# A change to a kernel

A Trainium2 kernel in raw Bass. Each change is traced through the code before it is run; then its result is given, and at the end why.

## The inputs

From the reference program:

~~~python
D_MODEL = 1024
BATCH = 1
SEQ = 1024
DEPTH = 1
DEC_BATCH = 8
DEC_SEQ = 8
PAST_LEN = 8192
PAGE_SIZE = 128
CONV_DIM = D_MODEL // 2
CONV_W = 3
GLA_HEADS = 4
GLA_DK = D_MODEL // 2
GLA_DV = D_MODEL
GLA_HEAD_K = GLA_DK // GLA_HEADS
GLA_HEAD_V = GLA_DV // GLA_HEADS
GLA_GATE_RANK = 16
GLA_GATE_TAU = 16.0
GLA_CHUNK = 16
PEER_HEADS = 8
PEER_NKEYS = 128
PEER_EXPERTS = PEER_NKEYS * PEER_NKEYS
PEER_QDIM = 256
PEER_HALF = PEER_QDIM // 2
PEER_TOPK = 16
PEER_BLOCK = 128
N_MOD = 6
EPS = 1e-6
IN_SIZES = (CONV_DIM, CONV_DIM, CONV_DIM, GLA_DK, GLA_DK, GLA_DV, GLA_DV, D_MODEL, D_MODEL, GLA_GATE_RANK)
W_IN_COLS = sum(IN_SIZES)
kernel_name = "hybrid_conv_gla_peer_decoder_step"
_drawn_inputs = setup_inputs
def setup_inputs(seed: int = 0) -> dict:
    key = jax.random.key(seed)
    ks = jax.random.split(key, 26)
    def nrm(k, shape, scale):
        return jax.random.normal(k, shape, jnp.float32) * scale
    def gain(k, width):
        return 1.0 + nrm(k, (DEPTH, width), 0.05)
    return {
        'x_prompt': nrm(ks[0], (BATCH, SEQ, D_MODEL), 1.0),
        'x_sample': nrm(ks[1], (DEC_BATCH, DEC_SEQ, D_MODEL), 1.0),
        'c_prompt': nrm(ks[2], (BATCH, D_MODEL), 1.0),
        'c_sample': nrm(ks[3], (DEC_BATCH, D_MODEL), 1.0),
        'state_conv': nrm(ks[4], (DEPTH, DEC_BATCH, CONV_W - 1, CONV_DIM), 1.0),
        'state_gla': nrm(ks[5], (DEPTH, DEC_BATCH, GLA_HEADS, GLA_HEAD_K, GLA_HEAD_V), 1.0),
        'norm_mix_pre': gain(ks[6], D_MODEL),
        'norm_mix_post': gain(ks[7], D_MODEL),
        'norm_ffn_pre': gain(ks[8], D_MODEL),
        'norm_ffn_post': gain(ks[9], D_MODEL),
        'w_ada': nrm(ks[10], (DEPTH, D_MODEL, N_MOD * D_MODEL), 0.5 * D_MODEL ** -0.5),
        'b_ada': nrm(ks[11], (DEPTH, N_MOD * D_MODEL), 0.02),
        'w_in': nrm(ks[12], (DEPTH, D_MODEL, W_IN_COLS), D_MODEL ** -0.5),
        'conv_w': nrm(ks[13], (DEPTH, CONV_W, CONV_DIM), CONV_W ** -0.5),
        'conv_b': nrm(ks[14], (DEPTH, CONV_DIM), 0.02),
        'w_alpha': nrm(ks[15], (DEPTH, GLA_GATE_RANK, GLA_DK), GLA_GATE_RANK ** -0.5),
        'b_alpha': nrm(ks[16], (DEPTH, GLA_DK), 0.1),
        'gla_norm_w': gain(ks[17], GLA_DV),
        'w_proj_a': nrm(ks[18], (DEPTH, CONV_DIM, D_MODEL), CONV_DIM ** -0.5),
        'w_proj_b': nrm(ks[19], (DEPTH, GLA_DV, D_MODEL), GLA_DV ** -0.5),
        'w_out': nrm(ks[20], (DEPTH, D_MODEL, D_MODEL), D_MODEL ** -0.5),
        'peer_wq': nrm(ks[21], (DEPTH, D_MODEL, PEER_HEADS * PEER_QDIM), D_MODEL ** -0.5),
        'peer_subkeys': nrm(ks[22], (DEPTH, PEER_HEADS, 2, PEER_NKEYS, PEER_HALF), PEER_HALF ** -0.5),
        'peer_u': nrm(ks[23], (DEPTH, PEER_EXPERTS, D_MODEL), D_MODEL ** -0.5),
        'peer_v': nrm(ks[24], (DEPTH, PEER_EXPERTS, D_MODEL), PEER_HEADS ** -0.5),
    }
def setup_inputs(seed=0):
    import zlib
    import numpy as np
    out = dict(_drawn_inputs(seed))
    spreads = {}
    factors = {'norm_ffn_post': 3.907, 'conv_b': 2.772}
    for name, (base, spread) in spreads.items():
        noise = np.random.default_rng([zlib.crc32(name.encode()), seed]).standard_normal(out[name].shape)
        drawn = base * np.exp(spread * noise) if base else spread * noise
        out[name] = __import__('jax').numpy.asarray(drawn.astype(out[name].dtype))
    for name, factor in factors.items():
        out[name] = (out[name] * factor).astype(out[name].dtype)
    return out
~~~

## The kernel

This version passes the check below. Parts that the changes do not touch are left out, as marked.

~~~python
import numpy as np
import concourse.bass as bass
from concourse import mybir
from concourse.alu_op_type import AluOpType as ALU
from contextlib import ExitStack
F32 = mybir.dt.float32
F32R = mybir.dt.float32r
BF16 = mybir.dt.bfloat16
U32 = mybir.dt.uint32
ACT = mybir.ActivationFunctionType
AX = mybir.AxisListType
P = 128
D = 1024
KD = D // P
SEQ = 1024
NSEQ, LSEQ = 8, 8
T = SEQ + NSEQ * LSEQ
NC = 1 + NSEQ
NT = -(-T // P)
TAIL = T - (NT - 1) * P
NST = NT - 1 + NSEQ
# ... lines 22 to 24 left out
H, DK, DV = 4, 128, 256
RANK = 16
TAU = 16.0
LV = 7
PH, NK, TOPK = 8, 128, 16
# ... lines 30 to 51 left out
def chunk_masks():
    sums = np.zeros((2, LV + 2, P, P), np.float32)
    pairs = np.zeros((2, LV + 1, P, P), np.float32)
    j, i = np.arange(P)[:, None], np.arange(P)[None, :]
    for kind, (n, size) in enumerate([(P, P), (TAIL, LSEQ)]):
# ... lines 57 to 65 left out
        sums[kind, LV] = ok & (j >= start) & (j <= i)
        sums[kind, LV + 1] = ok & (j > i) & (j < start + size)
        pairs[kind, LV] = ok & (i == j)
# ... lines 69 to 80 left out
    def sb(self, name, shape, dt=F32):
        return self.tensors.enter_context(self.nc.sbuf_tensor(f"{self.name}_{name}", shape, dt))
# ... lines 83 to 89 left out
def project3(nc, banks, w_hi, w_lo, rhs_hi, rhs_lo, nk):
    for bank, (t0, n) in zip(banks, TB):
        for k in range(nk):
            hi, lo = rhs_hi[:, k, t0:t0 + n], rhs_lo[:, k, t0:t0 + n]
# ... lines 94 to 97 left out
def split(nc, pool, hi, lo, raw, high, low, count):
    nc.gpsimd.tensor_copy(hi, raw).then_inc(high, 1)
    pool.wait_ge(high, count)
    nc.gpsimd.tensor_tensor(lo, raw, hi.bitcast(F32), ALU.subtract).then_inc(low, 1)
# ... lines 102 to 115 left out
def norm_roots(nc, act, s, banks, root, eps, width=D, base=0):
    for bank, (t0, n) in zip(banks, TB):
        nc.scalar.activation(root[:, t0:t0 + n], bank[:, 0:n], ACT.Ln, bias=eps[:, 0:1],
                             scale=1.0 / width).then_inc(s["logged"], 1)
    act.wait_ge(s["logged"], base + len(TB))
    nc.scalar.activation(root[:, :], root[:, :], ACT.Exp, scale=-0.5).then_inc(s["rooted"], 1)
def norm_sems(sc, tag=""):
    return {n: sc.sem(tag + n) for n in ("squared", "summed", "logged", "rooted")}
def modulate(nc, step, out, src, rstd, tmp, gain, shift, done):
    for k in range(KD):
# ... lines 126 to 133 left out
        nc.vector.tensor_tensor(otail, tail, per_sequence(shift[:, k, 1:NC]), ALU.add).then_inc(done, 1)
def residual(nc, step, x, m, rstd, tmp, gain, done):
    for k in range(KD):
# ... lines 137 to 141 left out
        step(nc.vector.scalar_tensor_tensor(out=x[:, k, 0:SEQ], in0=tmp[:, 0:SEQ], scalar=gain[:, k, 0:1],
                                            in1=x[:, k, 0:SEQ], op0=ALU.mult, op1=ALU.add))
        nc.vector.tensor_tensor(x[:, k, SEQ:T], x[:, k, SEQ:T], tmp[:, SEQ:T], ALU.add).then_inc(done, 1)
def condition_phase(nc, A, G):
    with Scope(nc, "cond") as sc:
        WN = 512
        NL = 6 * D // WN
        NBUF = 3
# ... lines 150 to 161 left out
        small_in, x_in, w_in = sc.sem("small_in"), sc.sem("x_in"), [sc.sem(f"w_in{b}") for b in range(NBUF)]
        sig, silu, w_used, r_out, t_mm, mod_out, own, ready, done, high, low = (sc.sem(n) for n in (
            "sig silu w_used r_out t_mm mod_out own ready done high low").split())
        ns = norm_sems(sc)
        PS = G["PS"]
# ... lines 167 to 169 left out
        def _(sp):
            for dst, src in ((c, A["cond"]), (bias, A["ada_bias"]), (gains, A["gains"])):
                sp.dma_start(dst[:], src).then_inc(small_in, 16)
# ... lines 173 to 190 left out
        def _(act):
            act.wait_ge(small_in, 48)
            nc.scalar.activation(sc_c[:], c[:], ACT.Sigmoid).then_inc(sig, 1)
            for n in range(NL):
                act.wait_ge(w_used, n + 1)
                if n >= 2:
                    act.wait_ge(t_mm, n - 1)
                nc.scalar.activation(rows_mod[:, n % 2, :], PS[0:NC, n % 2, 0:WN], ACT.Copy).then_inc(r_out, 1)
# ... lines 199 to 203 left out
            for k in range(KD):
                act.wait_ge(done, k + 1)
                nc.scalar.activation(h_hi[:, k, :], x[:, k, :], ACT.Copy).then_inc(high, 1)
        @block.tensor
        def _(pe):
            pe.wait_ge(ready, 6)
            pe.wait_ge(silu, 1)
            def transposes(n):
# ... lines 212 to 217 left out
                last.then_inc(t_mm, 1)
# ... lines 219 to 231 left out
        def _(dve):
            step = Steps(dve, own)
            dve.wait_ge(sig, 1)
            nc.vector.tensor_tensor(sc_c[:], sc_c[:], c[:], ALU.mult).then_inc(silu, 1)
            dve.wait_ge(small_in, 48)
            for n in range(NL):
                dve.wait_ge(t_mm, n + 1)
                nc.vector.tensor_tensor(mod[:, n * NF:(n + 1) * NF, :],
                                        PS[:, 2 + n % 2, 0:NF * NC].rearrange("p (b c) -> p b c", c=NC),
                                        bias[:, n * NF:(n + 1) * NF][:, :, None].broadcast_to([P, NF, NC]),
                                        ALU.add).then_inc(mod_out, 1)
            dve.wait_ge(mod_out, NL)
            for n, (shift, scale, gate) in enumerate(((0, 1, 2), (3, 4, 5))):
                seg = lambda q: mod[:, q * KD:(q + 1) * KD, :]
                g = lambda q: gains[:, q, :][:, :, None].broadcast_to([P, KD, NC])
                step(nc.vector.scalar_tensor_tensor(out=G["gain"][:, n], in0=seg(scale), scalar=1.0, in1=g(2 * n),
                                                    op0=ALU.add, op1=ALU.mult))
                step(nc.vector.tensor_tensor(G["gate"][:, n], seg(gate), g(2 * n + 1), ALU.mult))
                step(nc.vector.tensor_copy(G["shift"][:, n], seg(shift)))
            dve.wait_ge(ns["rooted"], 1)
            modulate(nc, step, x, x, root, tmp, G["gain"][:, 0], G["shift"][:, 0], done)
            for k in range(KD):
                dve.wait_ge(high, k + 1)
                nc.vector.tensor_tensor(h_lo[:, k, :], x[:, k, :], h_hi[:, k, :].bitcast(F32), ALU.subtract)
def heads_phase(nc, A, G):
    with Scope(nc, "gla") as sc:
        NW = 6
        NSLOT = 4
        SLOT = (0, 1, 2, 3, 0, 1)
# ... lines 261 to 287 stand in the diff
        sg = v[:].rearrange("p t e -> p (t e)")[:, 0:2 * T].rearrange("p (e t) -> p e t", e=2)
        flat = soft[:].rearrange("p t d -> p (t d)")[:, 0:T]
# ... lines 290 to 296 stand in the diff
        bank = lambda b: PS[:, b]
        tiles = [(t, rows(t), 0 if t < NT - 1 else 1) for t in range(NT)]
        assert NT % 2
        @block.sync
        def _(sp):
# ... lines 302 to 309 stand in the diff
                sp.dma_start(w[:, b % 2], A["w_heads"][i, b]).then_inc(w_in[b % 2], 16)
            for b in range(2):
                bring(0, b)
# ... lines 313 to 319 stand in the diff
                sp.dma_start(A["out_gla_s"][i], Ss[:]).then_inc(M["st_saved"], 16)
                sp.wait_ge(M["st_saved"], 32 * (i + 1))
                sp.sem_inc(M["st_free"], 1)
                sp.wait_ge(M["normed"], 2 * (i + 1))
                sp.dma_start(A["ob"][i], o[:]).then_inc(M["ob_saved"], 16)
            with sp.Fori(1, H) as i:
# ... lines 326 to 338 stand in the diff
        def _(pool):
            pool.wait_ge(M["small_in"], 128)
            split(nc, pool, lw_hi[:], lw_lo[:], w_low[:], M["lw_high"], M["lw_low"], 1)
            with pool.Fori(0, H) as i:
                for b in range(NW):
# ... lines 344 to 351 left out
                    split(nc, pool, w_hi[:, SLOT[b]], w_lo[:, SLOT[b]], w[:, b % 2], M["high"], M["low_part"], NW * i + b + 1)
        @block.tensor
        def _(pe):
# ... lines 355 to 357 left out
            for b, (t0, n) in enumerate(TB):
                for kk in range(KD):
                    hi, lo = h_hi[:, kk, t0:t0 + n], h_lo[:, kk, t0:t0 + n]
# ... lines 361 to 365 left out
            with pe.Fori(0, H) as i:
# ... lines 367 to 370 left out
                pe.wait_ge(M["rooted"], i + 1)
# ... lines 372 to 381 left out
                for t, n, _ in tiles:
                    if t >= 3:
                        pe.wait_ge(M["v_out"], NT * i + t - 2)
                    out = PS[0:n, 3 + t % 3, 0:DV]
                    for kk in range(KD):
                        hi, lo = h_hi[:, kk, t * P:t * P + n], h_lo[:, kk, t * P:t * P + n]
                        nc.tensor.matmul(out, hi, w_hi[:, 2:4, kk, :], start=(kk == 0), stop=False)
                        nc.tensor.matmul(out, hi, w_lo[:, 2:4, kk, :], start=False, stop=False)
                        last = nc.tensor.matmul(out, lo, w_hi[:, 2:4, kk, :], start=False, stop=(kk == KD - 1))
                    last.then_inc(M["v_mm"], 1)
                pe.wait_ge(M["z_abs"], 2 * i + 2)
                for b in range(2):
                    pe.wait_ge(M["low_part"], NW * i + 5 + b)
                    if b:
                        pe.wait_ge(M["v_out"], NT * i + NT)
                    for last in project3(nc, [bank(3 * b), bank(3 * b + 1), bank(3 * b + 2)], w_hi[:, b], w_lo[:, b],
# ... lines 398 to 461 stand in the diff
                    for e, src in enumerate((q, k)):
                        last = nc.tensor.matmul(PS[:, 3 + b, 0:n], G["ones"][:, :], src[:, t0:t0 + n],
                                                start=(e == 0), stop=(e == 1))
                last.then_inc(M["sums"], 1)
# ... lines 466 to 471 stand in the diff
                    nc.scalar.activation(q[:, t0:t0 + n], PS[:, b, 0:n], ACT.Copy,
                                         scale=float(DK) ** -0.5).then_inc(M["q_out"], 1)
                steps = Steps(act, M["act_own"], 4 * i)
                act.wait_ge(M["z_min"], 2 * i + 2)
                full = PS[:, 0:2, :].rearrange("p b (t d) -> p (b t) d", d=DK)
                nc.scalar.activation(soft[:, 0:NT - 1, :], full, ACT.Abs).then_inc(M["z_abs"], 1)
                nc.scalar.activation(soft[0:TAIL, NT - 1, :], PS[0:TAIL, 2, 0:DK], ACT.Abs).then_inc(M["z_abs"], 1)
                act.wait_ge(M["z_abs"], 2 * i + 2)
                for part in (soft[:, 0:NT - 1, :], soft[0:TAIL, NT - 1, :]):
                    steps(nc.scalar.activation(part, part, ACT.Exp, scale=-1.0))
                for n, part in ((P, soft[:, 0:NT - 1, :]), (TAIL, soft[0:TAIL, NT - 1, :])):
                    steps(nc.scalar.activation(part, part, ACT.Ln, bias=G["one"][0:n, 0:1]))
# ... lines 484 to 489 stand in the diff
                    nc.scalar.activation(r[:, b // 3, t0:t0 + n], PS[:, b, 0:n], ACT.Copy).then_inc(M["r_out"], 1)
# ... lines 491 to 514 stand in the diff
                act.wait_ge(M["sums"], i + 1)
                norm_roots(nc, act, {"logged": M["logged"], "rooted": M["rooted"]}, [bank(3), bank(4), bank(5)], flat,
                           G["eps"], DV, 3 * i)
                act.wait_ge(M["st_mm"], NST * (i + 1))
                nc.scalar.activation(sg, r[:], ACT.Sigmoid).then_inc(M["r_sig"], 1)
        @block.vector
        def _(dve):
            dve.wait_ge(M["small_in"], 128)
            nc.vector.memset(low[:, :], 1.0).then_inc(M["own"], 1)
            dve.wait_ge(M["own"], 1)
            dve.wait_ge(M["low_mm"], 1)
# ... lines 526 to 532 stand in the diff
                    dve.wait_ge(M["k_mm"], 3 * i + 1 + b)
# ... lines 534 to 593 stand in the diff
                dve.wait_ge(M["r_sig"], i + 1)
                for e in range(2):
# ... lines 596 to 601 stand in the diff
        self.n, self.used, self.sources = blocks, used, sources
        self.raw = sc.sb("w", [P, blocks, KD, P])
        self.hi, self.lo = sc.sb("w_hi", [P, blocks, KD, P], F32R), sc.sb("w_lo", [P, blocks, KD, P], F32R)
        self.high, self.low, self.passed = sc.sem("w_high"), sc.sem("w_low"), sc.sem("w_passed")
        self.landed = [sc.sem(f"w_in{b}") for b in range(blocks)]
    def bring(self, sp, steps):
        def step(i, later=True):
            for b, src in enumerate(self.sources):
                if later:
                    sp.wait_ge(self.low, self.n * (i - 1) + b + 1)
                nk = src(0).shape[1]
                sp.dma_start(self.raw[:, b, 0:nk], src(i)).then_inc(self.landed[b], 16)
        step(0, later=False)
        with sp.Fori(1, steps) as i:
            step(i)
    def split(self, nc, pool, steps):
        def step(i, later=True):
            for b, src in enumerate(self.sources):
                nk = src(0).shape[1]
                pool.wait_ge(self.landed[b], 16 * i + 16)
                if later:
                    sem, first, more = self.used(b)
                    pool.wait_ge(sem, more * (i - 1) + first)
                pool.sem_inc(self.passed, 1)
                split(nc, pool, self.hi[:, b, 0:nk], self.lo[:, b, 0:nk], self.raw[:, b, 0:nk], self.high, self.low,
                      self.n * i + b + 1)
        step(0, later=False)
        with pool.Fori(1, steps) as i:
            step(i)
# ... lines 631 to 633 left out
def split_inputs(nc, sc, tag, hi, lo, raw, source, chunks):
# ... lines 635 to 641 left out
    def highs(act):
        for k in range(chunks):
            act.wait_ge(landed[k % 2], 16 * (k // 2) + 16)
            nc.scalar.activation(hi[:, k, :], raw[:, k % 2, :], ACT.Copy).then_inc(high, 1)
    def lows(dve):
        for k in range(chunks):
            dve.wait_ge(high, k + 1)
            nc.vector.tensor_tensor(lo[:, k, :], raw[:, k % 2, :], hi[:, k, :].bitcast(F32), ALU.subtract).then_inc(low, 1)
    return fetch, highs, lows, low
def conv_phase(nc, A, G):
    with Scope(nc, "conv") as sc:
        NB = 6
        PS = G["PS"]
# ... lines 655 to 661 left out
        small_in, c_mm, h_mm, b_mm, c_out, u_out, b_out, conv_out, own, saved = (sc.sem(n) for n in (
# ... lines 663 to 668 left out
        def _(sp):
            for dst, src in ((taps, A["conv_w"]), (cbias, A["conv_b"]), (past, A["conv_state"])):
                sp.dma_start(dst[:], src).then_inc(small_in, 16)
# ... lines 672 to 681 left out
        def _(pe):
            with pe.Fori(0, CC // 2) as i:
                for n in range(NB):
                    c, kind = n // 3, n % 3
# ... lines 686 to 691 left out
                    for last in w.project(nc, pe, 2 * i + c, kind, sets(n), G["h_hi"], G["h_lo"]):
                        last.then_inc((c_mm, h_mm, b_mm)[kind], 1)
        @block.scalar
        def _(act):
            act.sem_inc(b_out, 3)
            with act.Fori(0, CC // 2) as i:
                for n in (0, 2, 3, 5):
# ... lines 699 to 704 left out
                    for b, (t0, m) in enumerate(TB):
                        act.wait_ge(mm, 6 * i + 3 * c + b + 1)
                        nc.scalar.activation(dst[:, t0:t0 + m], sets(n)[b][:, 0:m], ACT.Copy).then_inc(out, 1)
        @block.vector
        def _(dve):
            dve.sem_inc(u_out, 3)
            dve.sem_inc(conv_out, 1)
            dve.wait_ge(small_in, 48)
            step = Steps(dve, own)
            step(nc.vector.memset(up[:, 0:CW - 1], 0.0))
            with dve.Fori(0, CC // 2) as i:
                step = Steps(dve, own, 2 * OPS * i + 1)
                for c in range(2):
# ... lines 718 to 742 left out
                    nc.vector.tensor_tensor(a_in[:, ch].rearrange("p a t -> p (a t)"), y[:, :], bg[:, :],
                                            ALU.mult).then_inc(conv_out, 1)
                    dve.wait_ge(conv_out, 2 * i + c + 2)
                    assert step.n == OPS * (c + 1)
def gate_phase(nc, A, G):
    with Scope(nc, "side") as sc:
        PS = G["PS"]
        sig = sc.sb("sig", [P, 2, 2, T])
        mm, out, free = (sc.sem(n) for n in "mm out free".split())
# ... lines 752 to 788 left out
def merge_phase(nc, A, G):
    with Scope(nc, "merge") as sc:
        PS, merged = G["PS"], G["merged"]
# ... lines 792 to 795 left out
        parts = sc.sb("parts", [P, 2, T])
        mm, part, done = (sc.sem(n) for n in "mm part done".split())
# ... lines 798 to 826 left out
        def _(dve):
            dve.sem_inc(part, 6)
            lows(dve)
            with dve.Fori(0, KD) as i:
                dve.wait_ge(sig_in, 16 * i + 16)
                for n in range(2):
                    for b, (t0, m) in enumerate(TB):
                        dve.wait_ge(mm, 6 * i + 3 * n + b + 1)
                        nc.vector.tensor_tensor(parts[:, n, t0:t0 + m], sets(n)[b][:, 0:m], sig[:, n, t0:t0 + m],
                                                ALU.mult).then_inc(part, 1)
# ... lines 837 to 849 left out
        PS, merged = G["PS"], G["merged"]
# ... lines 851 to 926 left out
def keys_phase(nc, A, G):
    with Scope(nc, "keys") as sc:
        NB = 2
        PS = G["PS"]
# ... lines 931 to 941 left out
        sub_in, q_mm, q_out, s_mm, s_out, own, listed, passed, high, low, h_high, h_low, q_free, passed_pool = (sc.sem(n) for n in (
# ... lines 943 to 1034 left out
class Hidden:
    def __init__(self, sc, A, G, slots, banks, first):
        self.A, self.G, self.slots, self.banks, self.first, self.PS = A, G, slots, banks, first, G["PS"]
        self.u = sc.sb("u", [P, slots, KD, P])
        self.hi, self.lo = sc.sb("u_hi", [P, slots, KD, P], F32R), sc.sb("u_lo", [P, slots, KD, P], F32R)
        self.ge = sc.sb("ge", [P, slots, T])
        names = "u_in u_high u_low u_mm ge_out u_passed ge_free hid_saved".split()
        (_, self.high, self.low, self.mm, self.out, self.passed, self.free, _) = (sc.sem(n) for n in names)
        self.u_in = [sc.sem(f"u_in_{b}") for b in range(slots)]
        self.saved = [sc.sem(f"saved_{b}") for b in range(slots)]
    def bring(self, sp, n, slot, turn, reuse=True):
# ... lines 1046 to 1048 left out
    def split(self, nc, pool, n, slot, turn):
        pool.wait_ge(self.u_in[slot], 16 * turn + 16)
        pool.wait_ge(self.out, 3 * n + 3)
        pool.sem_inc(self.passed, 1)
        split(nc, pool, self.hi[:, slot], self.lo[:, slot], self.u[:, slot], self.high, self.low, n + 1)
    def multiply(self, nc, pe, n, slot, b):
# ... lines 1055 to 1059 left out
        for k in range(KD):
            hi, lo = h_hi[:, k, t0:t0 + m], h_lo[:, k, t0:t0 + m]
# ... lines 1062 to 1083 left out
def pick_phase(nc, A, G):
    with Scope(nc, "pick") as sc:
        PS = G["PS"]
        sums = sc.sb("sums", [P, PH, TOPK * TOPK])
# ... lines 1088 to 1094 left out
        own, t_mm, t_out, d_out, e_out, passed = (sc.sem(n) for n in "own t_mm t_out d_out e_out passed".split())
# ... lines 1096 to 1099 left out
        def tiles(eng, body):
# ... lines 1101 to 1122 left out
        def _(pool):
            def parts(i, chunks):
# ... lines 1125 to 1197 left out
def gates_phase(nc, A, G):
    with Scope(nc, "gates") as sc:
        PS, routeT = G["PS"], G["routeT"]
# ... lines 1201 to 1215 left out
        after = [units[len(units) * g // PER:len(units) * (g + 1) // PER] for g in range(PER)]
# ... lines 1217 to 1242 left out
        def _(pool):
            def parts(blk, b, last=False):
# ... lines 1245 to 1304 left out
def experts_phase(nc, A, G):
    with Scope(nc, "exp") as sc:
        PS, acc = G["PS"], G["acc"]
# ... lines 1308 to 1311 left out
        v_in, v_high, v_low, pr_out, w_high, w_low, v_mm, acc_out = (sc.sem(n) for n in (
# ... lines 1313 to 1343 left out
        def _(pe):
            def step(i, par, last_step):
                pe.wait_ge(w_low, NW * i + NW + 3)
                for m, (d, t0, n) in enumerate(v_tiles):
                    if m % len(TB) == 0:
                        pe.wait_ge(v_low, KD * i + d + 1)
                    pe.wait_ge(acc_out, NV * i + m + 1)
                    out = PS[:, m % NBANK, 0:n]
                    for c in range(CP):
                        hi, lo = w_hi[:, par, c, t0:t0 + n], w_lo[:, par, c, t0:t0 + n]
                        nc.tensor.matmul(out, v_hi[:, c, slices[d]], hi, start=(c == 0), stop=False)
                        nc.tensor.matmul(out, v_hi[:, c, slices[d]], lo, start=False, stop=False)
                        last = nc.tensor.matmul(out, v_lo[:, c, slices[d]], hi, start=False, stop=(c == CP - 1))
                    last.then_inc(v_mm, 1)
# ... lines 1358 to 1371 left out
            def step(i, par, last_step):
                if last_step:
                    return
                for d in range(KD):
                    for m in range(NW * d // KD, NW * (d + 1) // KD):
                        high_w(i + 1, m, 1 - par)
                    act.wait_ge(v_in, 16 * i + 32)
                    act.wait_ge(v_mm, NV * i + len(TB) * (d + 1))
                    high_v(d)
# ... lines 1381 to 1415 left out
            def step(i, par, last_step):
                dve.wait_ge(acc_out, NV * i + NBANK)
                for m, (d, t0, n) in enumerate(v_tiles):
                    if m % 2 == 0 and not last_step:
                        product(i + 1, m // 2)
                        if m:
                            low_w(i + 1, m // 2 - 1, 1 - par)
                    dve.wait_ge(v_mm, NV * i + m + 1)
                    nc.vector.tensor_tensor(acc[:, d, t0:t0 + n], acc[:, d, t0:t0 + n], PS[:, m % NBANK, 0:n],
                                            ALU.add).then_inc(acc_out, 1)
                if not last_step:
                    low_w(i + 1, NW - 1, 1 - par)
# ... lines 1428 to 1430 left out
        PS, acc = G["PS"], G["acc"]
# ... lines 1432 to 1461 left out
        G = {"PS": top.ps("PS", [P, 8, 512])}
# ... lines 1463 to 1494 left out
def arrange(i):
# ... lines 1496 to 1501 left out
    sums, pairs = chunk_masks()
    seq_rows = (np.arange(TAIL)[:, None] // LSEQ == np.arange(NSEQ)[None, :]).astype(np.float32)
# ... lines 1504 to 1534 left out
    arrays, A = {}, {}
    for name, a in arrange(inputs).items():
        arrays[f"in_{name}"] = a
        A[name] = nc.dram_tensor(f"in_{name}", a.shape, F32, kind="ExternalInput").ap()
    for name, shape in _OUTS.items():
        A[name] = nc.dram_tensor(name, shape, F32, kind="ExternalOutput").ap()
    for name, shape in _SCRATCH.items():
        A[name] = nc.dram_tensor(f"scratch_{name}", shape, F32, kind="Internal").ap()
# ... lines 1543 to 1550 left out
~~~

## The check

Each version is built for the chip and then run in the instruction-level simulator with its race detector on. The run must end, and the outputs must be finite and agree with the reference within bounds. A version can fail by a data race, a semaphore race, a deadlock, NaN or inf, wrong values, a read of memory that it has not written, or a refusal by the build. The simulator fills memory that was never written with NaN and refuses most reads of bytes that still belong to an earlier tile.

## Change 1, to the kernel above

~~~diff
--- before.py
+++ after.py
@@ -261,27 +261,31 @@
         h_hi, h_lo, PS = G["h_hi"], G["h_lo"], G["PS"]
         w = sc.sb("w", [P, 2, KD, P])
         w_hi, w_lo = sc.sb("w_hi", [P, NSLOT, KD, P], F32R), sc.sb("w_lo", [P, NSLOT, KD, P], F32R)
-        w_low = sc.sb("w_low", [P, KD, RANK])
         lw_hi, lw_lo = sc.sb("lw_hi", [P, KD, RANK], F32R), sc.sb("lw_lo", [P, KD, RANK], F32R)
         low = sc.sb("low", [RANK + 1, NT * P])
         w_alpha = sc.sb("w_alpha", [RANK + 1, H * DK])
         gnorm = sc.sb("gnorm", [P, 2 * H])
         q, k = sc.sb("q", [P, T]), sc.sb("k", [P, T])
         v = sc.sb("v", [P, NT, DV])
-        g = sc.sb("g", [P, NT, DK])
+        g_hi, g_lo = sc.sb("g_hi", [P, NT, DK], F32R), sc.sb("g_lo", [P, NT, DK], F32R)
         soft = sc.sb("soft", [P, NT, DK])
+        w_low = soft[:, 0, :].rearrange("p (k r) -> p k r", k=KD)
         r = sc.sb("r", [P, 2, T])
         o = sc.sb("o", [P, 2, T])
         E = sc.sb("E", [P, 2, LV + 2, P])
-        Q, K = sc.sb("Q", [P, LV, P]), sc.sb("K", [P, LV + 1, P])
-        Qc = sc.sb("Qc", [P, 2, P])
+        Qc = sc.sb("Qc", [P, 3, P])
+        decayed = sc.sb("decayed", [P, 4])
+        least = r[:].rearrange("p e t -> p (e t)")[:, 0:NT * DK].rearrange("p (t d) -> p t d", d=DK)
         sT = sc.sb("sT", [P, P])
         kT = sc.sb("kT", [P, P])
         seq_rows = sc.sb("seq_rows", [TAIL, NSEQ])
         S = sc.sb("S", [P, DV])
         Ss = sc.sb("Ss", [P, NSEQ, DV])
-        sums, pairs = sc.sb("sums", [P, LV + 2, P]), sc.sb("pairs", [P, LV + 1, P])
-        sums_s, pairs_s = sc.sb("sums_s", [TAIL, LV + 2, TAIL]), sc.sb("pairs_s", [TAIL, LV + 1, TAIL])
+        odd = Ss[:].rearrange("p s e -> p (s e)").rearrange("p (n l i) -> p n l i", n=2, i=P)
+        Q2 = (sc.sb("Q", [P, LV, P]), odd[:, 0, 0:LV])
+        K2 = (sc.sb("K", [P, LV + 1, P]), odd[:, 1, 0:LV + 1])
+        sums, pairs = sc.sb("sums", [P, LV + 2, P], F32R), sc.sb("pairs", [P, LV + 1, P])
+        sums_s, pairs_s = sc.sb("sums_s", [TAIL, LV + 2, TAIL], F32R), sc.sb("pairs_s", [TAIL, LV + 1, TAIL])
         SUMS, PAIRS = (sums, sums_s), (pairs, pairs_s)
         prod = soft[:, 0:LV + 1, :]
         kTs = E[0:TAIL, 1, 0:NSEQ, :]
@@ -290,7 +294,7 @@
         names = ("small_in low_ready low_mm q_mm k_mm q_out k_out z_mm z_min z_abs g_ready v_mm v_out r_mm r_out r_sig "
                  "e_mm e_exp qk s_mm s_red t_mm t_out o_mm o_out st_mm st_out kts st_in st_saved st_free "
                  "sq_ready sums own act_own scaled normed o_free ob_saved high low_part passed lw_high lw_low "
-                 "logged rooted").split()
+                 "logged rooted masked masks_set g_high").split()
         M = {n: sc.sem(n) for n in names}
         w_in = [sc.sem(f"w_in{b}") for b in range(2)]
         block = sc.block()
@@ -302,8 +306,8 @@
             sp.sem_inc(M["st_free"], 1)
             sp.sem_inc(M["o_free"], 1)
             for dst, src in ((w_low, A["w_low"]), (w_alpha, A["w_alpha"]), (gnorm, A["gla_norm"]),
-                             (seq_rows, A["seq_rows"]), (sums, A["mask_sums"][:, 0]), (pairs, A["mask_pairs"][:, 0]),
-                             (sums_s, A["mask_sums"][0:TAIL, 1, :, 0:TAIL]),
+                             (seq_rows, A["seq_rows"]), (E[:, 0], A["mask_sums"][:, 0]), (pairs, A["mask_pairs"][:, 0]),
+                             (E[0:TAIL, 1, :, 0:TAIL], A["mask_sums"][0:TAIL, 1, :, 0:TAIL]),
                              (pairs_s, A["mask_pairs"][0:TAIL, 1, :, 0:TAIL])):
                 sp.dma_start(dst[:], src).then_inc(M["small_in"], 16)
             def bring(i, b):
@@ -313,7 +317,9 @@
             for b in range(2, NW):
                 sp.wait_ge(M["low_part"], b - 1)
                 bring(0, b)
-            sp.dma_start(Ss[:], A["state"][0]).then_inc(M["st_in"], 16)
+            def states(i):
+                sp.wait_ge(M["s_mm"], NT * i + NT - 1)
+                sp.dma_start(Ss[:], A["state"][i]).then_inc(M["st_in"], 16)
             def put(i):
                 sp.wait_ge(M["st_out"], NST * (i + 1))
                 sp.dma_start(A["out_gla_p"][i], S[:]).then_inc(M["st_saved"], 16)
@@ -326,13 +332,14 @@
                 for b in range(2):
                     sp.wait_ge(M["low_part"], NW * i + b - 1)
                     bring(i, b)
+                states(i - 1)
                 put(i - 1)
-                sp.dma_start(Ss[:], A["state"][i]).then_inc(M["st_in"], 16)
                 for b in range(2, NW):
                     sp.wait_ge(M["low_part"], NW * i + b - 1)
                     bring(i, b)
                 sp.wait_ge(M["ob_saved"], 16 * i)
                 sp.sem_inc(M["o_free"], 1)
+            states(H - 1)
             put(H - 1)
             sp.wait_ge(M["ob_saved"], 16 * H)
         @block.gpsimd
@@ -398,64 +405,71 @@
                                          h_hi, h_lo, KD):
                         last.then_inc(M["r_mm"], 1)
                 pe.wait_ge(M["r_out"], 6 * i + 6)
-                pe.wait_ge(M["g_ready"], 2 * i + 2)
+                pe.wait_ge(M["g_ready"], 4 * i + 4)
                 def exponents(t, n, kind):
                     if t >= 1:
                         pe.wait_ge(M["e_exp"], NT * i + t)
                     for b in range(3):
-                        last = nc.tensor.matmul(PS[:, b, 0:384].rearrange("p (l i) -> p l i", l=3)[:, :, 0:n],
-                                                g[0:n, t, :], SUMS[kind][0:n, 3 * b:3 * b + 3, 0:n],
-                                                start=True, stop=True)
+                        out = PS[:, b, 0:384].rearrange("p (l i) -> p l i", l=3)[:, :, 0:n]
+                        mask = SUMS[kind][0:n, 3 * b:3 * b + 3, 0:n]
+                        nc.tensor.matmul(out, g_hi[0:n, t, :], mask, start=True, stop=False)
+                        last = nc.tensor.matmul(out, g_lo[0:n, t, :], mask, start=False, stop=True)
                     last.then_inc(M["e_mm"], 1)
+                def results(t, n, kind):
+                    if t >= 1:
+                        pe.wait_ge(M["st_out"], NST * i + t)
+                        pe.wait_ge(M["o_out"], NT * i + t)
+                    for e in range(2) if t >= 1 else ():
+                        nc.tensor.matmul(PS[:, 6, e * P:e * P + n], S[:, e * P:(e + 1) * P], Qc[:, t % 3, 0:n],
+                                         start=(e == 0), stop=False, skip_group_check=True)
+                    pe.wait_ge(M["s_red"], NT * i + t + 1)
+                    for e in range(2):
+                        last = nc.tensor.matmul(PS[:, 6, e * P:e * P + n], v[0:n, t, e * P:(e + 1) * P],
+                                                sT[0:n, 0:n], start=(t == 0 and e == 0), stop=True,
+                                                skip_group_check=True)
+                    last.then_inc(M["o_mm"], 1)
+                    pe.wait_ge(M["t_out"], NT * i + t + 1)
+                    nc.tensor.matmul(PS[:, 7, 0:DV], kT[0:n, :], v[0:n, t, :],
+                                     start=True, stop=True).then_inc(M["st_mm"], 1)
                 exponents(*tiles[0])
+                exponents(*tiles[1])
                 for t, n, kind in tiles:
-                    if t + 1 < NT:
-                        exponents(*tiles[t + 1])
+                    Q, K = Q2[t % 2], K2[t % 2]
                     pe.wait_ge(M["qk"], 3 * (NT * i + t) + 3)
                     if t >= 1:
-                        pe.wait_ge(M["s_red"], NT * i + t)
                         pe.wait_ge(M["t_out"], NT * i + t)
                     nc.tensor.transpose(PS[:, 5, 0:DK], K[:, LV, :], G["ident"][:, :]).then_inc(M["t_mm"], 1)
+                    if t >= 1:
+                        pe.wait_ge(M["masked"], NT * i + t)
                     for l in range(LV + 1):
                         lhs = K[:, l, 0:n] if l < LV else k[:, t * P:t * P + n]
                         rhs = Q[:, l, 0:n] if l < LV else q[:, t * P:t * P + n]
                         last = nc.tensor.matmul(PS[0:n, 3 + l // 4, l % 4 * P:l % 4 * P + n], lhs, rhs,
                                                 start=True, stop=True)
                     last.then_inc(M["s_mm"], 1)
-                    if t < NT - 1:
-                        pe.wait_ge(M["t_out"], NT * i + t + 1)
-                        if t >= 1:
-                            pe.wait_ge(M["st_out"], NST * i + t)
-                            pe.wait_ge(M["o_out"], NT * i + t)
-                        for e in range(2) if t >= 1 else ():
-                            nc.tensor.matmul(PS[:, 6, e * P:e * P + n], S[:, e * P:(e + 1) * P], Qc[:, t % 2, 0:n],
-                                             start=(e == 0), stop=False, skip_group_check=True)
-                        nc.tensor.matmul(PS[:, 7, 0:DV], kT[0:n, :], v[0:n, t, :],
-                                         start=True, stop=True).then_inc(M["st_mm"], 1)
-                        pe.wait_ge(M["s_red"], NT * i + t + 1)
-                        for e in range(2):
-                            last = nc.tensor.matmul(PS[:, 6, e * P:e * P + n], v[0:n, t, e * P:(e + 1) * P],
-                                                    sT[0:n, 0:n], start=(t == 0 and e == 0), stop=True,
-                                                    skip_group_check=True)
-                        last.then_inc(M["o_mm"], 1)
-                    else:
-                        pe.wait_ge(M["s_red"], NT * i + t + 1)
-                        pe.wait_ge(M["o_out"], NT * i + t)
-                        pe.wait_ge(M["st_in"], 16 * i + 16)
-                        for e in range(2):
-                            last = nc.tensor.matmul(PS[:, 6, e * P:e * P + n], v[0:n, t, e * P:(e + 1) * P],
-                                                    sT[0:n, 0:n], start=True, stop=False)
-                            for s in range(NSEQ):
-                                last = nc.tensor.matmul(PS[:, 6, e * P + s * LSEQ:e * P + (s + 1) * LSEQ],
-                                                        Ss[:, s, e * P:(e + 1) * P],
-                                                        Qc[:, t % 2, s * LSEQ:(s + 1) * LSEQ],
-                                                        start=False, stop=(s == NSEQ - 1))
-                        last.then_inc(M["o_mm"], 1)
-                        pe.wait_ge(M["kts"], i + 1)
-                        for s in range(NSEQ):
-                            pe.wait_ge(M["st_out"], NST * i + NT - 1 + max(s - 1, 0))
-                            nc.tensor.matmul(PS[:, 7 if s % 2 else 4, 0:DV], kTs[:, s, :], v[0:n, t, :],
-                                             start=True, stop=True).then_inc(M["st_mm"], 1)
+                    if t >= 1:
+                        results(*tiles[t - 1])
+                    if t + 2 < NT:
+                        exponents(*tiles[t + 2])
+                t, n, kind = tiles[NT - 1]
+                pe.wait_ge(M["s_red"], NT * i + t + 1)
+                pe.wait_ge(M["o_out"], NT * i + t)
+                pe.wait_ge(M["st_in"], 16 * i + 16)
+                for e in range(2):
+                    last = nc.tensor.matmul(PS[:, 6, e * P:e * P + n], v[0:n, t, e * P:(e + 1) * P],
+                                            sT[0:n, 0:n], start=True, stop=False)
+                    for s in range(NSEQ):
+                        last = nc.tensor.matmul(PS[:, 6, e * P + s * LSEQ:e * P + (s + 1) * LSEQ],
+                                                Ss[:, s, e * P:(e + 1) * P],
+                                                Qc[:, t % 3, s * LSEQ:(s + 1) * LSEQ],
+                                                start=False, stop=(s == NSEQ - 1))
+                last.then_inc(M["o_mm"], 1)
+                pe.wait_ge(M["kts"], i + 1)
+                pe.wait_ge(M["masked"], NT * i + NT)
+                for s in range(NSEQ):
+                    pe.wait_ge(M["st_out"], NST * i + NT - 1 + max(s - 1, 0))
+                    nc.tensor.matmul(PS[:, 7 if s % 2 else 4, 0:DV], kTs[:, s, :], v[0:n, t, :],
+                                     start=True, stop=True).then_inc(M["st_mm"], 1)
                 pe.wait_ge(M["sq_ready"], i + 1)
                 pe.wait_ge(M["st_out"], NST * (i + 1))
                 for b, (t0, n) in enumerate(TB):
@@ -466,6 +480,10 @@
         @block.scalar
         def _(act):
             act.sem_inc(M["rooted"], 1)
+            act.wait_ge(M["small_in"], 128)
+            nc.scalar.activation(sums[:], E[:, 0], ACT.Copy).then_inc(M["masks_set"], 1)
+            nc.scalar.activation(sums_s[:], E[0:TAIL, 1, :, 0:TAIL], ACT.Copy).then_inc(M["masks_set"], 1)
+            act.wait_ge(M["masks_set"], 2)
             with act.Fori(0, H) as i:
                 for b, (t0, n) in enumerate(TB):
                     act.wait_ge(M["q_mm"], 3 * i + 1 + b)
@@ -484,6 +502,11 @@
                 for t, n, _ in tiles:
                     act.wait_ge(M["v_mm"], NT * i + t + 1 + NT)
                     nc.scalar.activation(v[0:n, t, :], PS[0:n, 3 + t % 3, 0:DV], ACT.Copy).then_inc(M["v_out"], 1)
+                    if t == 3:
+                        act.wait_ge(M["g_ready"], 4 * i + 2)
+                        nc.scalar.activation(g_hi[:, 0:NT - 1, :], soft[:, 0:NT - 1, :], ACT.Copy).then_inc(M["g_high"], 1)
+                        nc.scalar.activation(g_hi[0:TAIL, NT - 1, :], soft[0:TAIL, NT - 1, :],
+                                             ACT.Copy).then_inc(M["g_high"], 1)
                 for b in range(6):
                     act.wait_ge(M["r_mm"], 6 * i + b + 1 + 6)
                     t0, n = TB[b % 3]
@@ -491,24 +514,28 @@
                 def exps(t, n, kind):
                     act.wait_ge(M["e_mm"], NT * i + t + 1)
                     if t >= 2:
-                        act.wait_ge(M["st_out"], NST * i + t - 1)
+                        act.wait_ge(M["qk"], 3 * (NT * i + t - 2) + 3)
                     src = PS[:, 0:3, 0:384].rearrange("p b (l i) -> p b l i", l=3)[:, :, :, 0:n]
                     dst = E[:, t % 2].rearrange("p (b l) i -> p b l i", l=3)[:, :, :, 0:n]
                     nc.scalar.activation(dst, src, ACT.Exp).then_inc(M["e_exp"], 1)
-                exps(*tiles[0])
-                for t, n, kind in tiles:
-                    if t + 1 < NT:
-                        exps(*tiles[t + 1])
-                    act.wait_ge(M["t_mm"], NT * i + t + 1)
-                    if t >= 1:
-                        act.wait_ge(M["st_mm"], NST * i + t)
-                    nc.scalar.activation(kT[0:n, :], PS[0:n, 5, 0:DK], ACT.Copy).then_inc(M["t_out"], 1)
+                def output(t, n, kind):
                     act.wait_ge(M["o_mm"], NT * i + t + 1)
                     if t == 0:
                         act.wait_ge(M["o_free"], i + 1)
                     nc.scalar.activation(o[:, :, t * P:t * P + n],
                                          PS[:, 6, 0:2 * P].rearrange("p (e i) -> p e i", e=2)[:, :, 0:n],
                                          ACT.Copy).then_inc(M["o_out"], 1)
+                exps(*tiles[0])
+                exps(*tiles[1])
+                for t, n, kind in tiles:
+                    if t >= 1:
+                        output(*tiles[t - 1])
+                        act.wait_ge(M["st_mm"], NST * i + t)
+                    act.wait_ge(M["t_mm"], NT * i + t + 1)
+                    nc.scalar.activation(kT[0:n, :], PS[0:n, 5, 0:DK], ACT.Copy).then_inc(M["t_out"], 1)
+                    if t + 2 < NT:
+                        exps(*tiles[t + 2])
+                output(*tiles[NT - 1])
                 act.wait_ge(M["o_out"], NT * i + NT)
                 nc.scalar.activation(q[:, :], o[:, 0, :], ACT.Square)
                 nc.scalar.activation(k[:, :], o[:, 1, :], ACT.Square).then_inc(M["sq_ready"], 1)
@@ -526,7 +553,7 @@
             for b, (t0, n) in enumerate(TB):
                 last = nc.vector.tensor_copy(low[0:RANK, t0:t0 + n], PS[0:RANK, b, 0:n])
             last.then_inc(M["low_ready"], 1)
-            OWN = NT + 4
+            OWN = 4
             with dve.Fori(0, H) as i:
                 step = Steps(dve, M["own"], OWN * i + 1)
                 for b, (t0, n) in enumerate(TB):
@@ -534,60 +561,72 @@
                     nc.vector.tensor_copy(k[:, t0:t0 + n], PS[:, 3 + b, 0:n]).then_inc(M["k_out"], 1)
                 dve.wait_ge(M["z_mm"], i + 1)
                 full = PS[:, 0:2, :].rearrange("p b (t d) -> p (b t) d", d=DK)
-                nc.vector.tensor_scalar(g[:, 0:NT - 1, :], full, 0.0, 1.0 / TAU, ALU.min, ALU.mult).then_inc(M["z_min"], 1)
-                nc.vector.tensor_scalar(g[0:TAIL, NT - 1, :], PS[0:TAIL, 2, 0:DK], 0.0, 1.0 / TAU,
+                nc.vector.tensor_scalar(least[:, 0:NT - 1, :], full, 0.0, 1.0 / TAU, ALU.min, ALU.mult).then_inc(M["z_min"], 1)
+                nc.vector.tensor_scalar(least[0:TAIL, NT - 1, :], PS[0:TAIL, 2, 0:DK], 0.0, 1.0 / TAU,
                                         ALU.min, ALU.mult).then_inc(M["z_min"], 1)
                 dve.wait_ge(M["z_min"], 2 * i + 2)
                 dve.wait_ge(M["act_own"], 4 * i + 4)
-                for gg, ss in ((g[:, 0:NT - 1, :], soft[:, 0:NT - 1, :]), (g[0:TAIL, NT - 1, :], soft[0:TAIL, NT - 1, :])):
-                    nc.vector.scalar_tensor_tensor(out=gg, in0=ss, scalar=-1.0 / TAU, in1=gg, op0=ALU.mult,
+                parts = [tuple(a[0:n, t] for a in (soft, least, g_hi, g_lo))
+                         for n, t in ((P, slice(0, NT - 1)), (TAIL, slice(NT - 1, NT)))]
+                for gg, low_z, _, _ in parts:
+                    nc.vector.scalar_tensor_tensor(out=gg, in0=gg, scalar=-1.0 / TAU, in1=low_z, op0=ALU.mult,
                                                    op1=ALU.add).then_inc(M["g_ready"], 1)
+                dve.wait_ge(M["g_high"], 2 * i + 2)
+                for gg, _, hi, lo in parts:
+                    nc.vector.tensor_tensor(lo, gg, hi.bitcast(F32), ALU.subtract).then_inc(M["g_ready"], 1)
+                dve.wait_ge(M["g_ready"], 4 * i + 4)
                 def decay(t, n, kind):
-                    tok, Et = slice(t * P, t * P + n), E[:, t % 2]
+                    tok, Et, Q, K = slice(t * P, t * P + n), E[:, t % 2], Q2[t % 2], K2[t % 2]
                     dve.wait_ge(M["e_exp"], NT * i + t + 1)
+                    if t >= 4:
+                        dve.wait_ge(M["st_out"], NST * i + t - 3)
+                    if t < NT - 1:
+                        nc.vector.tensor_copy(decayed[:, t % 4:t % 4 + 1], Et[:, LV, n - 1:n])
                     nc.vector.tensor_tensor(Q[:, :, 0:n], Et[:, 0:LV, 0:n],
                                             q[:, None, tok].broadcast_to([P, LV, n]), ALU.mult).then_inc(M["qk"], 1)
                     nc.vector.tensor_tensor(K[:, 0:LV, 0:n], Et[:, 0:LV, 0:n],
                                             k[:, None, tok].broadcast_to([P, LV, n]), ALU.mult).then_inc(M["qk"], 1)
-                    nc.vector.tensor_tensor(Qc[:, t % 2, 0:n], Et[:, LV, 0:n], q[:, tok], ALU.mult)
+                    nc.vector.tensor_tensor(Qc[:, t % 3, 0:n], Et[:, LV, 0:n], q[:, tok], ALU.mult)
                     nc.vector.tensor_tensor(K[:, LV, 0:n], Et[:, LV + 1, 0:n], k[:, tok], ALU.mult).then_inc(M["qk"], 1)
+                def state(t, n, kind):
+                    dve.wait_ge(M["st_mm"], NST * i + t + 1)
+                    if t == 0:
+                        nc.vector.tensor_copy(S[:, :], PS[:, 7, 0:DV]).then_inc(M["st_out"], 1)
+                    else:
+                        dve.wait_ge(M["st_out"], NST * i + t)
+                        nc.vector.scalar_tensor_tensor(out=S[:, :], in0=S[:, :], scalar=decayed[:, t % 4:t % 4 + 1],
+                                                       in1=PS[:, 7, 0:DV], op0=ALU.mult,
+                                                       op1=ALU.add).then_inc(M["st_out"], 1)
                 decay(*tiles[0])
+                dve.wait_ge(M["st_free"], i + 1)
+                decay(*tiles[1])
                 for t, n, kind in tiles:
-                    Et = E[:, t % 2]
                     dve.wait_ge(M["s_mm"], NT * i + t + 1)
-                    if t + 1 < NT:
-                        if t >= 1:
-                            dve.wait_ge(M["o_mm"], NT * i + t)
-                        decay(*tiles[t + 1])
-                    step(nc.vector.tensor_tensor(prod[0:n, :, 0:n],
-                                                 PS[0:n, 3:5, :].rearrange("p b (l i) -> p (b l) i", i=P)[:, :, 0:n],
-                                                 PAIRS[kind][0:n, :, 0:n], ALU.mult))
+                    if t >= 1:
+                        dve.wait_ge(M["s_red"], NT * i + t)
+                    nc.vector.tensor_tensor(prod[0:n, :, 0:n],
+                                            PS[0:n, 3:5, :].rearrange("p b (l i) -> p (b l) i", i=P)[:, :, 0:n],
+                                            PAIRS[kind][0:n, :, 0:n], ALU.mult).then_inc(M["masked"], 1)
+                    dve.wait_ge(M["masked"], NT * i + t + 1)
                     if t >= 1:
                         dve.wait_ge(M["o_mm"], NT * i + t)
                     nc.vector.tensor_reduce(sT[0:n, 0:n], prod[0:n, :, 0:n].rearrange("p l i -> p i l"), AX.X,
                                             ALU.add).then_inc(M["s_red"], 1)
-                    if t < NT - 1:
-                        dve.wait_ge(M["st_mm"], NST * i + t + 1)
-                        if t == 0:
-                            dve.wait_ge(M["st_free"], i + 1)
-                            nc.vector.tensor_copy(S[:, :], PS[:, 7, 0:DV]).then_inc(M["st_out"], 1)
-                        else:
-                            dve.wait_ge(M["st_out"], NST * i + t)
-                            nc.vector.scalar_tensor_tensor(out=S[:, :], in0=S[:, :], scalar=Et[:, LV, n - 1:n],
-                                                           in1=PS[:, 7, 0:DV], op0=ALU.mult,
-                                                           op1=ALU.add).then_inc(M["st_out"], 1)
-                    else:
-                        dve.wait_ge(M["t_out"], NT * i + NT)
-                        dve.wait_ge(M["st_out"], NST * i + NT - 1)
-                        nc.vector.tensor_tensor(kTs, kT[0:n, None, :].broadcast_to([n, NSEQ, DK]),
-                                                seq_rows[:, :, None].broadcast_to([n, NSEQ, DK]),
-                                                ALU.mult).then_inc(M["kts"], 1)
-                        for s in range(NSEQ):
-                            dve.wait_ge(M["st_mm"], NST * i + NT + s)
-                            nc.vector.scalar_tensor_tensor(out=Ss[:, s, :], in0=Ss[:, s, :],
-                                                           scalar=Et[:, LV, (s + 1) * LSEQ - 1:(s + 1) * LSEQ],
-                                                           in1=PS[:, 7 if s % 2 else 4, 0:DV], op0=ALU.mult,
-                                                           op1=ALU.add).then_inc(M["st_out"], 1)
+                    if t >= 1:
+                        state(*tiles[t - 1])
+                    if t + 2 < NT:
+                        decay(*tiles[t + 2])
+                Et = E[:, (NT - 1) % 2]
+                dve.wait_ge(M["t_out"], NT * i + NT)
+                nc.vector.tensor_tensor(kTs, kT[0:n, None, :].broadcast_to([n, NSEQ, DK]),
+                                        seq_rows[:, :, None].broadcast_to([n, NSEQ, DK]),
+                                        ALU.mult).then_inc(M["kts"], 1)
+                for s in range(NSEQ):
+                    dve.wait_ge(M["st_mm"], NST * i + NT + s)
+                    nc.vector.scalar_tensor_tensor(out=Ss[:, s, :], in0=Ss[:, s, :],
+                                                   scalar=Et[:, LV, (s + 1) * LSEQ - 1:(s + 1) * LSEQ],
+                                                   in1=PS[:, 7 if s % 2 else 4, 0:DV], op0=ALU.mult,
+                                                   op1=ALU.add).then_inc(M["st_out"], 1)
                 dve.wait_ge(M["rooted"], i + 2)
                 for e in range(2):
                     step(nc.vector.tensor_tensor(o[:, e, :], o[:, e, :], flat, ALU.mult))
@@ -596,6 +635,7 @@
                     step(nc.vector.tensor_tensor(r[:, e, :], r[:, e, :], sg[:, e, :], ALU.mult))
                     nc.vector.scalar_tensor_tensor(out=o[:, e, :], in0=o[:, e, :], scalar=gnorm[:, bass.ds(2 * i + e, 1)],
                                                    in1=r[:, e, :], op0=ALU.mult, op1=ALU.mult).then_inc(M["normed"], 1)
+                dve.wait_ge(M["normed"], 2 * i + 2)
                 assert step.n == OWN
 class Weights:
     def __init__(self, sc, blocks, used, sources):
~~~

### Trace

1. Hunks in order.
- Allocations: `g` becomes `g_hi`/`g_lo` (F32R). `w_low` becomes a view of `soft[:, 0]` and `least` a view of `r`. Odd-tile Q and K become views of `Ss`, `Qc` gets 3 slots, `decayed` gets 4 columns, and the sums masks become F32R.
- Semaphores: `masked`, `masks_set`, `g_high`.
- Sync: masks land in `E`. The `Ss` load moves behind `s_mm`.
- PE: split exponents two tiles ahead, `results(t-1)` delayed, last tile after the loop.
- ACT: mask copies, `g_hi` copies, `output` delayed, `exps` two ahead.
- DVE: `least`, low parts, `decayed`, `state` delayed, `OWN = 4`, a `normed` wait.

2. Constants: T=1088, NT=9, TAIL=64, NST=16, LV=7. `Ss` has 8*256=2048 elements per partition and `odd` is 2*8*128=2048. `least` needs 1152 of `r`'s 2176. `w_low` needs 8*16=128, one row of `soft`. All views fit.

3. Space. In bytes per partition, the scope holds:
- w 8192, w_hi+w_lo 32768, lw 1024, low 4608, w_alpha 2048, gnorm 32: 48672.
- q,k 8704, v 9216, g_hi+g_lo 9216, soft 4608, r 8704, o 8704, E 9216: 107040.
- Qc 1536, decayed 16, sT+kT 1024, seq_rows 32, S 1024, Ss 8192, Q 3584, K 4096: 126544.
- sums 4608, pairs 4096, sums_s 2304, pairs_s 2048: 139600.

`h_hi` and `h_lo` add 2*34816 if held at T columns, giving 209232. Ones and identity (1024) and the three modulation tensors (about 1728) give about 211984. The Trainium skill's SBUF page gives about 208 KiB, 212992. The sum fits by about 1 KB, but the allocation lines of `G` are left out, so a small risk stays. The net growth is 4608+512+16-512=4624.

4. Start. Are the masks written before they are read? Eight DMAs give `small_in` 128. ACT waits for 128, copies `E[:, 0]` and `E[0:TAIL, 1, :, 0:TAIL]`, then runs `act.wait_ge(M["masks_set"], 2)` before any head. PE reads `sums` only after `r_out` 6i+6, which ACT raises later. `exps` overwrites `E` later on ACT as well. Does ACT's Abs overwrite `w_low` too early? Pool reads it to make `lw_low`. ACT's Abs follows `z_min`, which follows `z_mm`, and z needs `low_ready`, which follows `low_mm`. PE's wait on `lw_low` is in left-out lines, but those matmuls need the split in the passing version too.

5. Gate values. DVE writes `least` and raises `z_min`. ACT turns `soft` into the logs (`act_own` 4i+4). DVE combines them in `soft`, `g_ready` 4i+2. ACT at t==3 waits for 4i+2, copies to `g_hi`, and raises `g_high` to 2i+2. DVE subtracts and reaches `g_ready` 4i+4, which PE awaits. Does ACT write `r` while `least` is still needed? Its `r_out` copies come after the 4i+2 wait, by which time both reads of `least` have ended. Does next-head `least` overwrite a live `r`? `r_sig` covers ACT's read, and `dve.wait_ge(M["normed"], 2 * i + 2)` covers DVE's. The wait at t==3 cannot cycle, because DVE needs nothing from `v_out` there.

6. Exponents. Both operands are F32R, the output is one bank of 384 columns, and hi uses `start=True` and lo `start=False` in each bank. Masks of 0 and 1 are exact, and hi plus lo carries the value.

7. Pipeline, t=0: PE issues exponents 0 and 1, the second after `e_exp` 1. It waits `qk` 3, transposes, writes scores (`s_mm` 1), then exponents(2) after `e_exp` 2. ACT has done exps 0 and 1; it copies kT (`t_out` 1) and runs exps(2) after `qk` 3. DVE has done decay 0 and 1, then mask, reduce (`s_red` 1) and decay(2). No cycle.

8. Middle, t=4: PE waits `qk` 15, `t_out` 4, `masked` 4, raises `s_mm` 5, then results(3) waits `st_out` 3, `o_out` 3, `s_red` 4, `t_out` 4. DVE's state(2) in trip 3 gives `st_out` 3, and ACT's output(2) in trip 3 gives `o_out` 3. DVE trip 4 waits `o_mm` 4, supplied by results(3), then state(3) waits `st_mm` 4. decay(6) waits `e_exp` 7, supplied by ACT after `e_mm` 7 and `qk` 15. All are supplied by earlier work.

9. Slot reuse. decay(t+2) overwrites Q and K of tile t after DVE's wait on `s_mm` t+1; the transpose precedes the scores, and the TensorE page states that matmuls complete in program order. `Qc` slot (t+2)%3 equals (t-1)%3, and `o_mm` t has been awaited. `E` slot t%2 is overwritten after the third `qk` of tile t-2, which follows the `decayed` copy.

10. `decayed` is written with no increment and read as a scalar. The Vector page says a [P,1] scalar read by the next op without a semaphore is stale. Here the copy precedes the third `qk` increment on a FIFO engine, PE waits for that `qk`, and `state(t)` waits for `st_mm` t+1. That closes it. Slot t%4 was last read by state(t-4), whose `st_out` count t-3 is awaited. Across heads, `st_out` to `sums` to `rooted` orders it.

11. `Ss`. Its last odd use is tile 7. Sync waits `s_mm` 9i+8, exactly tile 7's scores, then loads. Tile 8 uses the separate buffer. PE waits `st_in` 16i+16 before reading. Does the next head's decay(1) hit the outgoing copy? `dve.wait_ge(M["st_free"], i + 1)` precedes it, and `st_free` follows `st_saved` 32(i+1). Does the load wait for something that waits for it? In sync trip i the two earlier `bring` calls need `low_part` 6i, all from head i-1's projections before its chunks. `s_mm` does not need `st_in`. Closed.

12. Banks. 3 and 4: rewritten after `masked` t; the last stage's bank 4 follows `masked` 9i+9. Bank 5: `t_out` t. Bank 6: `o_out` t. Bank 7: `st_out` t. Banks 0-2: `e_exp`. In bank 6 at t=0 only e=0 starts; the PSUM page says this clears the bank's bits, so e=1 overwrites correctly.

13. End of head. results 0..7 give `st_mm` 8 and `o_mm` 8; the tail adds 8 and 1. s=0 and s=1 wait `st_out` 16i+8, from state(7) in DVE trip 8. `kTs` overwrites `E[:, 1]` after decay(7), whose value for state(7) is in `decayed`. Next-head exps follow `e_mm`, issued after PE's `st_out` 16(i+1). After DVE's loop n is 64. `step` runs 2+2=4 times, matching `OWN`.

14. No fault is found. The riskiest access is odd-tile Q/K in `Ss`, closed by `sp.wait_ge(M["s_mm"], NT * i + NT - 1)` and the early `st_free` wait. The remaining doubt is the small SBUF margin. The forecast is a pass.

Verdict before the run: it passes the check (chance of passing: 87 in 100).

### Result

The version passed the check.

## Why change 1 passed

A near version failed with a data race:

~~~text
RaceCondition: Single-core race (core 0)
WRITE(gla_r) without proper synchronization with prior op READ(gla_r) which is DVE instruction #157, but this WRITE is only synchronized with DVE instructions through #156.
[cut]
~~~

From that version to this one:

~~~diff
--- before.py
+++ after.py
@@ -636,4 +636,5 @@
                     nc.vector.scalar_tensor_tensor(out=o[:, e, :], in0=o[:, e, :], scalar=gnorm[:, bass.ds(2 * i + e, 1)],
                                                    in1=r[:, e, :], op0=ALU.mult, op1=ALU.mult).then_inc(M["normed"], 1)
+                dve.wait_ge(M["normed"], 2 * i + 2)
                 assert step.n == OWN
 class Weights:
~~~

The place most easily broken is the new life of `r`. The change makes `least` a view of `r`, so each head's two `tensor_scalar` instructions write bytes that the previous head's last two `scalar_tensor_tensor` instructions read as `in1=r[:, e, :]`. The first writes elements 0 to 1023 of the flattened `r`, all inside `r[:, 0, :]`; only the second, on the tail tile, writes elements 1024 to 1151 and so reaches `r[:, 1, :]`, which starts at 1088. Before the change that write went to the separate buffer `g`.

The line that keeps it right is `dve.wait_ge(M["normed"], 2 * i + 2)`. Each head increments `normed` twice, so 2i+2 includes the e=1 read, and Vector passes this point only when both are complete.

The near version differs by that line alone. Its message reports a WRITE of `gla_r` against a READ by DVE instruction #157, synchronized only through #156. The message does not name the writer. The likely pair is the e=1 `scalar_tensor_tensor` as #157 and the next head's second `tensor_scalar`, the write through `least` that reaches `r[:, 1, :]`. The printed waits before that write are on `k_mm` and `z_mm`, and neither depends on this last `normed` increment. The sync engine does wait for it, but `o_free` returns to ACT's `output`, after the write.

The rule, that here Vector's write after its own read needs a wait that covers the read's completion, comes from the message. The Vector page measures only stale reads after writes. Whether the missing wait would harm a chip is not run.

The trace in hindsight. The forecast was right. Step 5 decided it: it asked whether the next head's `least` overwrites a live `r` and closed that with the `normed` wait, the line the near version lacks. Recounted: 139600 bytes for the scope, net growth 4624, the load's wait at 9i+8, and `st_out` 16i+8 before the first two tail state products.

Step 14 named odd-tile Q and K in `Ss` as the riskiest access; the near run broke at `r`, which step 5 had already closed. Step 3 assumed the sizes of `h_hi`, `h_lo` and the rest of `G`, whose allocations are left out; the pass settles that the build found room. Step 4 leaned on a left-out wait for `lw_low`.

To carry over. When a buffer inside a loop becomes a view of another that is read at the end of the loop body, check that a wait or an explicit drain that covers that last read stands before the writing engine's next write to those bytes, even when both instructions run on the same Vector queue.
